# A change to a kernel

A Trainium2 kernel in raw Bass. Each change is traced through the code before it is run; then its result is given, and at the end why.

## The inputs

From the reference program:

~~~python
D_MODEL = 1024
BATCH = 1
SEQ = 256
DEPTH = 2
D_MIX = D_MODEL
D_POOL = D_MIX // 2
POOL_WINDOWS = (2, 4, 8, 16)
N_POOL_GROUPS = len(POOL_WINDOWS)
POOL_GROUP_DIM = D_POOL // N_POOL_GROUPS
D_ATTN = D_MIX - D_POOL
NA_HEAD_DIM = 32
NA_HEADS = D_ATTN // NA_HEAD_DIM
D_IN = D_POOL + 3 * D_ATTN
GRID_W = 64
NA_KH_MAX = 8
NA_KW = 16
D_FF = 4 * D_MODEL
N_EXPERTS = 8
TOP_K = 2
D_FF_EXPERT = (7 * D_MODEL) // 2
MOE_BLOCK = 256
RMS_EPS = 1e-6
N_DENSE = (DEPTH + 1) // 2
N_MOE = DEPTH // 2
kernel_name = 'hybrid_pool_natten_moe_encoder'
_drawn_inputs = setup_inputs
def setup_inputs(seed: int = 0) -> dict:
    key = jax.random.key(seed)
    ks = jax.random.split(key, 17)
    f32 = jnp.float32
    def nrm(k, shape, scale):
        return jax.random.normal(k, shape, f32) * scale
    def gain(k, shape):
        return 1.0 + 0.05 * jax.random.normal(k, shape, f32)
    return {
        'x': nrm(ks[0], (BATCH, SEQ, D_MODEL), 1.0),
        'mix_norm_pre': gain(ks[1], (DEPTH, D_MODEL)),
        'mix_norm_post': gain(ks[2], (DEPTH, D_MODEL)),
        'ffn_norm_pre': gain(ks[3], (DEPTH, D_MODEL)),
        'ffn_norm_post': gain(ks[4], (DEPTH, D_MODEL)),
        'w_in': nrm(ks[5], (DEPTH, D_MODEL, D_IN), D_MODEL ** -0.5),
        'pool_w': nrm(ks[6], (DEPTH, N_POOL_GROUPS, POOL_GROUP_DIM, POOL_GROUP_DIM), POOL_GROUP_DIM ** -0.5),
        'pool_scale': gain(ks[7], (DEPTH, D_POOL)),
        'na_rpb': nrm(ks[8], (DEPTH, NA_HEADS, 2 * NA_KH_MAX - 1, 2 * NA_KW - 1), 0.1),
        'w_out': nrm(ks[9], (DEPTH, D_MIX, D_MODEL), D_MIX ** -0.5),
        'dense_w_gate': nrm(ks[10], (N_DENSE, D_MODEL, D_FF), D_MODEL ** -0.5),
        'dense_w_up': nrm(ks[11], (N_DENSE, D_MODEL, D_FF), D_MODEL ** -0.5),
        'dense_w_down': nrm(ks[12], (N_DENSE, D_FF, D_MODEL), D_FF ** -0.5),
        'moe_router': nrm(ks[13], (N_MOE, D_MODEL, N_EXPERTS), D_MODEL ** -0.5),
        'moe_w_gate': nrm(ks[14], (N_MOE, N_EXPERTS, D_MODEL, D_FF_EXPERT), D_MODEL ** -0.5),
        'moe_w_up': nrm(ks[15], (N_MOE, N_EXPERTS, D_MODEL, D_FF_EXPERT), D_MODEL ** -0.5),
        'moe_w_down': nrm(ks[16], (N_MOE, N_EXPERTS, D_FF_EXPERT, D_MODEL), D_FF_EXPERT ** -0.5),
    }
def setup_inputs(seed=0):
    import zlib
    import numpy as np
    out = dict(_drawn_inputs(seed))
    spreads = {}
    factors = {}
    for name, (base, spread) in spreads.items():
        noise = np.random.default_rng([zlib.crc32(name.encode()), seed]).standard_normal(out[name].shape)
        drawn = base * np.exp(spread * noise) if base else spread * noise
        out[name] = __import__('jax').numpy.asarray(drawn.astype(out[name].dtype))
    for name, factor in factors.items():
        out[name] = (out[name] * factor).astype(out[name].dtype)
    return out
~~~

## The kernel

This version passes the check below. Parts that the changes do not touch are left out, as marked.

~~~python
from contextlib import ExitStack
import concourse.bass as bass
from concourse import mybir
from concourse.alu_op_type import AluOpType as ALU
ACT = mybir.ActivationFunctionType
AX = mybir.AxisListType
F32 = mybir.dt.float32
F32R = mybir.dt.float32r
I32 = mybir.dt.int32
P = 128
D = 1024
DT = D // P
S = 256
NT = S // P
# ... lines 15 to 17 left out
HEADS = 16
HD = 32
ROWS, COLS = 4, 64
QC = 32
WIN = 40
WIN0 = 24
KWIN = 16
RPB_H, RPB_R = 15 * 31, 31
SEEN = 3 * RPB_R + (WIN - 1) + 8 + 1
WORDS = -(-4 * 4 * SEEN // 32) * 32
RW = 3 * RPB_H + SEEN
MASKED = -1e30
EPS = 1e-6
POOL_PAD = 8
FE = 3584
DBLOCKS = 4096 // C4
NE = 8
CAP = 96
PAIR = 64
ITEM_CAP = (CAP, PAIR, CAP, CAP, PAIR, CAP, CAP, PAIR)
ITEM_RANK = (0, 5, 1, 2, 6, 3, 4, 7)
EXTRA = 5
ITEMS = NE + EXTRA
FH = FE // 2
FJ = FH // 4
DJ = D // 4
FT = FH // P
Q = 32
TG = CAP // Q
GROUPS = 8
RING = 3
STAGE = 3
MIX_LOADS = 6
DENSE_LOADS = 3 * DBLOCKS
MOE0 = 2 * MIX_LOADS + DENSE_LOADS
assert 2 * MOE0 % STAGE == 0
UNIT = FE
SLOTS = 12
H_SLOT = 10
EXTRA_SLOTS = 8
def ffn_order(blocks):
    order = [("gate", 0), ("up", 0)]
    for b in range(1, blocks):
        order += [("gate", b), ("down", b - 1), ("up", b)]
    return order + [("down", blocks - 1)]
DENSE = ffn_order(DBLOCKS)
FILL_ENGINE = (0, 1, 0, 0, 0, 1, 0, 1)
FILLS = (FILL_ENGINE.count(0), FILL_ENGINE.count(1))
UNITS = 3 * DT
EXTRA_TURNS = UNITS // EXTRA_SLOTS
HALF_UNITS = DT // 2
BANKS = 2 * TG
PARTS = BANKS - 1
# ... lines 71 to 77 stand in the diff
K_IOTA = 3 * P
K_MASK = K_IOTA + P
K_EDGE = K_MASK + 2 * WIN
K_LT = K_EDGE + 64
K_KEY = K_LT + 64
K_RANK = K_KEY + NE
K_EID = K_RANK + NE
K_CAP = K_EID + NE
K_ZERO = K_CAP + NE
K_EPS = K_ZERO + 2
K_SUM = K_EPS + 1
K_ALL = K_SUM + NE
def mixing_first_load(layer):
    return layer * (MIX_LOADS + DENSE_LOADS)
def hybrid_encoder(nc, x, mix_pre, mix_post, ffn_pre, ffn_post, w_in, pool_w, pool_scale, rpb,
                   w_out, d_gate, d_up, d_down, router, e_gate, e_up, e_down, consts, out):
    with ExitStack() as ctx:
        def sem(name):
            return ctx.enter_context(nc.semaphore(name))
        plan_top = [-(-nc.sbuf_base // 32) * 32]
        def sb(name, shape, dt=F32, over=None, skip=0):
            size = 4
            for n in shape[1:]:
                size *= n
            if over is None:
                at = plan_top[0]
                plan_top[0] += -(-size // 32) * 32
            else:
                at = addr[over] + skip
            addr[name] = at
            return nc.alloc_sbuf_tensor_at(name, shape, dt, offset=at)
        addr = {}
        bias = sb("bias", [P, HEADS * 2 * ROWS * WIN])
        qT = sb("qT", [P, 4, S])
        kT = sb("kT", [P, 4, S])
        vv = sb("vv", [P, NT, C4])
        win_a = sb("win_a", [P, S + 2 * POOL_PAD])
        ring = sb("ring", [P, RING, 8 * C4])
        w_hi = sb("w_hi", [P, STAGE, 8 * C2], F32R)
        w_lo = sb("w_lo", [P, STAGE, 8 * C2], F32R)
        uT = sb("uT", [P, 4, S + 2 * POOL_PAD])
        pt23 = sb("pt23", [P, 2, D])
        h = sb("h", [P, NT, D])
        gpost = sb("gpost", [P, D])
        win_b = sb("win_b", [P, S + 2 * POOL_PAD])
        router_sb = sb("router_sb", [P, DT, Q])
        rows = sb("rows", [8, P])
        cols = sb("cols", [P, 8])
        assert addr["bias"] + 4 * UNIT * H_SLOT <= addr["h"] and addr["win_b"] <= addr["bias"] + 4 * UNIT * (H_SLOT + 1)
        sb("spare", [P, (addr["bias"] + 4 * UNIT * SLOTS - plan_top[0]) // 4])
        hs = sb("hs", [P, NT, D])
        hT_hi = sb("hT_hi", [P, DT, S], F32R)
        hT_lo = sb("hT_lo", [P, DT, S], F32R)
        gpre = sb("gpre", [P, D])
        cst = sb("cst", [P, K_ALL])
        st = sb("st", [P, 64])
        prob = sb("prob", [P, 2, 4, ROWS, COLS])
        poolw = sb("poolw", [P, 4, P])
        ypT_lo = sb("ypT_lo", [P, 4, S], F32R)
        delta = sb("delta", [P, 4, S])
        negmax = sb("negmax", [P, 2, 4])
        sums = sb("sums", [P, 2, 4])
        rinv = sb("rinv", [P, 2, 4])
        rt = sb("rt", [P, 512])
        item_pos = sb("item_pos", [P, NT, ITEMS + 1])
        item_gate = sb("item_gate", [P, NT, ITEMS + 1])
        cur = sb("cur", [P, 3, NT])
        plan = sb("plan", [1, 8], I32)
        order = sb("order", [1, 8], I32)
        assert plan_top[0] <= nc.sbuf_usable_end
        prob_b = sb("prob_b", [P, 2, 4, ROWS, COLS], over="spare")
        assert addr["prob_b"] + 4 * 8 * ROWS * COLS <= addr["hs"]
        pt01 = sb("pt01", [P, 2, D], over="hs")
        assert max(4 * RW, 3 * WORDS) <= 4 * 2 * D
        rwords = [sb("rwords_a", [P, RW], over="pt23"), sb("rwords_b", [P, RW], over="ypT_lo")]
        words0 = [sb(f"words0_{k}", [P, 4 * SEEN], over="pt23", skip=WORDS * k) for k in range(3)]
        words0.append(sb("words0_3", [P, 4 * SEEN], over="ypT_lo"))
        junk = sb("junk", [P, NT, D], over="hT_lo")
        win_c = sb("win_c", [P, S + 2 * POOL_PAD], over="qT")
        win_d = sb("win_d", [P, S + 2 * POOL_PAD], over="qT", skip=2048)
        hT_full = sb("hT_full", [P, DT, S], over="hT_hi")
        lgT = sb("lgT", [P, S], over="poolw", skip=4 * (DT * CAP + TG * DJ))
        ypT_hi = sb("ypT_hi", [P, 4, S], F32R, over="hT_hi")
        yaT_hi = sb("yaT_hi", [P, 4, S], F32R, over="hT_lo")
        yaT_lo = sb("yaT_lo", [P, 4, S], F32R, over="hT_lo", skip=4 * 4 * S)
        dhid_hi = sb("dhid_hi", [P, 4, S], F32R, over="qT")
        dhid_lo = sb("dhid_lo", [P, 4, S], F32R, over="kT")
        dsilu = sb("dsilu", [P, 2, C4], over="vv")
        facc = sb("facc", [P, NT, D], over="prob")
        hid = sb("hid", [P, 2, TG, FJ], over="hT_hi")
        e = hid[:, :, :, :].rearrange("p h s (t r) -> p h s t r", r=Q)
        hidp = sb("hidp", [P, 2, FT, Q], over="hT_hi", skip=4 * 2 * TG * FJ)
        xT = sb("xT", [P, TG, DT, Q], over="poolw")
        y = sb("y", [P, TG, DJ], over="poolw", skip=4 * DT * CAP)
# ... lines 172 to 177 stand in the diff
        ones = cst[:, K_ONE:K_ONE + P]
        iota = cst[:, K_IOTA:K_IOTA + P]
        key_off = cst[:, K_KEY:K_KEY + NE]
        item_rank = cst[:, K_RANK:K_RANK + NE]
        numbers = cst[:, K_EID:K_EID + NE]
        caps = cst[:, K_CAP:K_CAP + NE]
        quad_sum = cst[:, K_SUM:K_SUM + NE]
        mask = cst[:, K_MASK:K_MASK + 2 * WIN].rearrange("p (b j) -> p b j", b=2)
        edge = cst[:, K_EDGE:K_EDGE + 64].rearrange("p (g s e) -> p g s e", g=4, s=2)
        before = cst[:, K_LT:K_LT + 64].rearrange("p (e f) -> p e f", e=NE)
        biasv = bias[:, :].rearrange("p (h b i j) -> p h b i j", h=HEADS, b=2, i=ROWS)
        def query_order(ap):
            v = ap.rearrange("p (r b c) -> p r b c", b=2, r=ROWS)
            a = [list(d) for d in v.ap]
            return bass.AP(v.tensor, v.offset + QC - 1, a[:-1] + [[-1, QC]])
        def token_order(ap):
            v = ap.rearrange("p (n c) -> p n c", c=QC)
            a = [list(d) for d in v.ap]
            return bass.AP(v.tensor, v.offset + QC - 1, a[:-1] + [[-1, QC]])
        def heads_out(part):
            b, m0, m1 = ((0, 0, 4), (1, 0, 2), (1, 2, 4))[part]
            views = [a[:, m0:m1, :].rearrange("p e (r c) -> p (e r) c", r=ROWS)[:, :, QC * b:QC * (b + 1)]
                     for a in (yaT_hi, yaT_lo)]
            return views + [token_order(pd[:, b * C4 + m0 * P:b * C4 + m1 * P])]
        def probs(g):
            return (prob, prob_b)[g // 4][:, g % 2]
        def pt(k):
            t = pt01 if k < 2 else pt23
            return t[:, k % 2, :].rearrange("p (k m q) -> p k m q", k=2, m=4)
        def columns_half(ap, c):
            return ap.rearrange("p (t n) -> p t n", t=DT)[:, :, c * C2:(c + 1) * C2]
        def halves(seq, rows_first):
            out_ = []
            for c in range(2):
                n = 2 * seq + c
                src = ring[:, seq % RING, :]
                hi, lo = w_hi[:, n % STAGE, :], w_lo[:, n % STAGE, :]
                if rows_first:
                    out_.append((src[:, c * 8 * C2:(c + 1) * 8 * C2], hi, lo))
                else:
                    out_.append((columns_half(src, c), hi.rearrange("p (t n) -> p t n", t=DT),
                                 lo.rearrange("p (t n) -> p t n", t=DT)))
            return out_
        def rows_first(seq):
            j = seq % (MIX_LOADS + DENSE_LOADS)
            return 4 <= j < MIX_LOADS or (j >= MIX_LOADS and DENSE[j - MIX_LOADS][0] == "down")
        psum = ctx.enter_context(nc.psum_tensor("psum", [P, 8 * C4], F32))
        pa, pb, pc, pd = (psum[:, 2 * C4 * n:2 * C4 * (n + 1)] for n in range(4))
        half_landed = [sem(f"half_landed{i}") for i in range(2)]
        w_landed = [sem(f"w_landed{i}") for i in range(RING)]
        unit_landed = [sem(f"unit_landed{i}") for i in range(SLOTS)]
        unit_done = sem("unit_done")
# ... lines 230 to 312 left out
        out_landed = sem("out_landed")
        h_parked = sem("h_parked")
        h_back = sem("h_back")
        gpost_back = sem("gpost_back")
        def wait_fill(eng, layer, f):
            n = FILL_ENGINE[f]
            eng.wait_ge((fill_act, fill_dve)[n], FILLS[n] * layer + FILL_ENGINE[:f + 1].count(n))
        def word_buffer(layer, quarter):
            return rwords[quarter % 2] if layer else words0[quarter]
        def load_rwords(eng, layer, quarter):
            n = 4 * layer + quarter
            first = layer * HEADS * RPB_H + 4 * quarter * RPB_H + 7 * RPB_R + RPB_R // 2 - 8
            if layer:
                eng.wait_ge(bias_part, 2 * (n - 1))
            for r in range(ROWS):
                at = first - RPB_R * r - (QC - 1)
                dst = word_buffer(layer, quarter)[QC * r:QC * (r + 1), :]
                if layer:
                    src = bass.AP(rpb.tensor, at, [[1, QC], [1, RW]])
                else:
                    src = bass.AP(rpb.tensor, at, [[1, QC], [RPB_H, 4], [1, SEEN]])
                    dst = dst.rearrange("p (h n) -> p h n", h=4)
                eng.dma_start(dst, src).then_inc(rwords_landed[layer][quarter], 16)
        def window_delta(eng, link, layer, g, bufs):
            w = 2 << g
            src, n = uT[:, g, :], S + 2 * POOL_PAD
            for k in range(g + 1):
                n -= 1 << k
                dst = bufs[k % 2]
                link(eng.tensor_tensor(dst[:, 0:n], src[:, 0:n], src[:, (1 << k):(1 << k) + n], ALU.add))
                src = dst
            at = POOL_PAD - w // 2
            mean = src[:, at:at + S]
            link(eng.tensor_scalar(mean, mean, 1.0 / w, None, ALU.mult))
            ends = bass.AP(src, mean.offset, [list(mean.ap[0]), [S - 8, 2], [1, 8]])
            link(eng.tensor_tensor(ends, ends, edge[:, g], ALU.mult))
            return eng.tensor_tensor(delta[:, g, :], mean, uT[:, g, POOL_PAD:POOL_PAD + S], ALU.subtract)
        MH = 2 * MOE0
        def quad(j):
            return slice(Q * j, Q * (j + 1))
        def bank(half, s):
            return (pa, pb, pc)[s][:, half * C4:half * C4 + FJ]
        def ready_count(i, half, s, groups):
            return i * BANKS + (half * TG + (TG if s == groups - 1 else s + 1))
        def bank_step(s, groups):
            return TG - s if s == groups - 1 else 1
        def bank_count(half, s, groups):
            return half * TG + s + 1 if groups == TG else (1, 3, 5)[2 * half + s]
        def count_step(half, s, groups):
# ... lines 362 to 371 stand in the diff
        down_out = (pd[:, 0:DJ], pd[:, C4:C4 + DJ], pd[:, DJ:2 * DJ])
        comb_out = (pb[:, 0:C4], pb[:, C4:2 * C4], pc[:, 0:C4], pc[:, C4:2 * C4])
        last_out = (pc[:, 0:C4], pc[:, C4:2 * C4], pd[:, 0:C4], pd[:, C4:2 * C4])
        end_out = ((pa[:, 0:DJ], pa[:, C4:C4 + DJ], pb[:, 0:DJ], pb[:, C4:C4 + DJ]),
                   (pc[:, 0:DJ], pc[:, C4:C4 + DJ], pd[:, 0:DJ], pd[:, C4:C4 + DJ]))
        def by_bank(ap):
            return ap.rearrange("p (b n) -> p b n", b=4)
        total = [psum[:, 4 * C4 * t:4 * C4 * (t + 1)].rearrange("p (b n) -> p b n", b=4)[:, :, 0:DJ] for t in range(NT)]
        block = ctx.enter_context(nc.Block())
        @block.sync
        def _(sp):
            sp.dma_start(h[:, :, :], x[0].rearrange("(t p) n -> p t n", p=P)).then_inc(x_landed, 16)
            sp.dma_start(gpre[:, :], mix_pre[0].partition_broadcast(P)).then_inc(gpre0_landed, 16)
            sp.dma_start(ident, consts[:, K_ID:K_ID + P]).then_inc(ident_landed, 16)
            def load(seq, src, tiles):
                if seq >= RING:
                    sp.wait_ge(split_ready, 2 * (seq - RING) + 2)
                dst = ring[:, seq % RING, :].rearrange("p (t n) -> p t n", t=tiles)
                if seq < 2:
                    sp.dma_start(dst[:, :, 0:C2], src[:, :, 0:C2]).then_inc(half_landed[seq], 16)
                    dst, src = dst[:, :, C2:C4], src[:, :, C2:C4]
                if seq == 1:
                    load_rwords(sp, 0, 0)
                sp.dma_start(dst, src).then_inc(w_landed[seq % RING], 16)
                if seq == 0:
                    sp.dma_start(cst[:, P:K_ALL], consts[:, P:K_ALL]).then_inc(cst_landed, 16)
                if seq == 1:
                    load_rwords(sp, 0, 1)
                if seq == 2:
                    load_rwords(sp, 0, 2)
                    load_rwords(sp, 0, 3)
            def by_tile(w):
                return w.rearrange("(t p) n -> p t n", p=P)
            for layer in range(DEPTH):
                s0 = mixing_first_load(layer)
                wi, wo = by_tile(w_in[layer]), by_tile(w_out[layer])
                for j, c in enumerate((1, 2, 3, 0)):
                    load(s0 + j, wi[:, :, c * C4:(c + 1) * C4], DT)
                load(s0 + 4, wo[:, 4:8, :], 4)
                load(s0 + 5, wo[:, 0:4, :], 4)
                if layer == 0:
                    for j, (what, b) in enumerate(DENSE):
                        cut = slice(b * C4, (b + 1) * C4)
                        if what == "down":
                            load(MIX_LOADS + j, by_tile(d_down[0, cut]), 4)
# ... lines 417 to 432 stand in the diff
            sp.wait_ge(delta_dve_ready, DEPTH)
            load_unit(0, zeroth, 1)
            sp.wait_ge(pv_done, GROUPS * DEPTH)
            sp.wait_ge(delta_ready, 3 * DEPTH)
            for u in range(2, 5):
                sp.wait_ge(split_ready, 2 * (MOE0 - 4 + u))
                load_unit(0, zeroth, u)
            for u in range(5, 9):
                sp.wait_ge(half_done, MH - max(7 - u, 0))
                load_unit(0, zeroth, u)
            sp.wait_ge(rms_post, 2 * 3)
            load_unit(0, zeroth, 9)
            sp.wait_ge(h_parked, 16 * NT)
            sp.wait_ge(hs_ready, 2 * 4)
            load_unit(0, zeroth, 10)
            sp.wait_ge(logits_done, 1)
            load_unit(0, zeroth, 11)
            for u in range(SLOTS, UNITS):
                sp.wait_ge(unit_done, TAKEN[u] + 1)
                load_unit(0, zeroth, u)
            sp.wait_ge(order_ready, 1)
# ... lines 454 to 461 stand in the diff
            sp.wait_ge(plan_ready, 1)
            extra = sp.value_load(plan[0:1, 7:8], min_val=0, max_val=EXTRA)
            with sp.Fori(0, EXTRA) as n:
                with sp.If(n < extra):
                    expert = bass.ds(sp.value_load(plan[0:1, bass.ds(n, 1)], min_val=0, max_val=NE - 1), 1)
                    for u in range(UNITS):
                        sp.wait_ge(unit_done, (n + NE) * UNITS + max(u - EXTRA_SLOTS + 1, 0))
                        load_unit(n + NE, expert, u)
            for t in range(NT):
                sp.wait_ge(h_ready, 2 * 3 + t + 1)
                sp.dma_start(out[0, t * P:(t + 1) * P, :], h[:, t, :]).then_inc(out_landed, 16)
            sp.wait_ge(out_landed, 16 * NT)
        @block.gpsimd
        def _(pool):
            steps = [0]
            def link(ins):
                steps[0] += 1
                ins.then_inc(pool_step, 1)
                pool.wait_ge(pool_step, steps[0])
            def load_gpre(n):
                src = (mix_pre if n % 2 == 0 else ffn_pre)[n // 2]
                pool.wait_ge(hs_ready, 2 * n)
                pool.dma_start(gpre[:, :], src.partition_broadcast(P)).then_inc(gpre_landed, 16)
            def load_gpost(n):
                src = (mix_post if n % 2 == 0 else ffn_post)[n // 2]
                if n:
                    pool.wait_ge(h_ready, 2 * n)
                pool.dma_start(gpost[:, :], src.partition_broadcast(P)).then_inc(gpost_landed, 16)
            def build_bias(layer):
                for quarter in range(4):
                    pool.wait_ge(rwords_landed[layer][quarter], 64)
                    for b in range(2):
                        at = word_buffer(layer, quarter)[:, 8 - 8 * b:]
                        words = bass.AP(at.tensor, at.offset,
                                        [list(at.ap[0]), [RPB_H if layer else SEEN, 4], [RPB_R, ROWS], [1, WIN]])
                        m = mask[:, b, :].unsqueeze(1).unsqueeze(1).broadcast_to([P, 4, ROWS, WIN])
                        first = 8 * (quarter // 2) + quarter % 2
                        pool.tensor_tensor(biasv[:, first:first + 7:2, b], words, m, ALU.add).then_inc(bias_part, 1)
                    if layer and quarter < 2:
                        load_rwords(pool, layer, quarter + 2)
            def window_means(layer):
                wait_fill(pool, layer, 6)
                for g in range(3):
                    if g == 2:
                        wait_fill(pool, layer, 7)
                    window_delta(pool, link, layer, g, (win_a, win_b)).then_inc(delta_ready, 1)
                    pool.wait_ge(delta_ready, 3 * layer + g + 1)
            def plan_items():
# ... lines 510 to 621 left out
        def _(pe):
# ... lines 623 to 630 left out
            def open_half(n, dsts, half):
                w = [a.rearrange("p (t n) -> p t n", t=DT) for a in (w_hi[:, half % STAGE, :], w_lo[:, half % STAGE, :])]
                pe.wait_ge(hT_hi_ready, 4 * n + 4)
                for part in range(2):
                    if half == part == 0:
# ... lines 636 to 638 left out
                    for f in range(2):
                        for dt in range(4 * part, 4 * part + 4):
                            mm(dsts[f], w[0][:, dt, f * P:(f + 1) * P], hT_hi[:, dt, :], start=part == f == dt == 0,
                               stop=False, skip_group_check=True)
                for kind, (k, tok) in ((1, (0, hT_lo)), (2, (1, hT_hi))):
                    if kind == 2:
                        pe.wait_ge(split_ready, half + 1)
                    for f in range(2):
                        for dt in range(DT):
                            if kind == 1 and f == 0 and dt % 4 == 0:
                                pe.wait_ge(hT_ready, 4 * n + 3 + dt // 4)
                            ins = mm(dsts[f], w[k][:, dt, f * P:(f + 1) * P], tok[:, dt, :],
                                     start=False, stop=kind == 2 and dt == DT - 1, skip_group_check=True)
# ... lines 652 to 655 left out
            def transposes(n):
                for t in range(NT):
# ... lines 658 to 660 left out
                    for dt in range(DT):
# ... lines 662 to 665 left out
                        ins = pe.transpose(bank[:, dt * P:(dt + 1) * P], hs[:, t, dt * P:(dt + 1) * P], ident)
                        if dt % 4 == 3:
                            ins.then_inc(hs_tp, 1)
            def mixing(layer):
                h0 = 2 * mixing_first_load(layer)
                def fill(f, part):
                    if part == 0 and f >= 2:
                        wait_fill(pe, layer, f - 2)
                    parts = [w.rearrange("p (t n) -> p t n", t=DT) for w in split_half(h0 + f)]
                    dst = pc[:, (f % 2) * C4 + part * C2:(f % 2) * C4 + (part + 1) * C2]
                    for dt in range(DT):
                        tok = (hT_hi[:, dt, :], hT_lo[:, dt, :])
                        if f in (4, 5):
                            still = [a[:, part * P:(part + 1) * P] for a in tok]
                            moving = [w[:, dt, :] for w in parts]
                        else:
                            still = [w[:, dt, part * P:(part + 1) * P] for w in parts]
                            moving = tok
                        ins = product(dst, still, moving, dt == 0, dt == DT - 1)
                    if part == 1:
                        ins.then_inc(half_done, 1)
                def scores(g):
# ... lines 688 to 693 left out
                    for mi in range(2):
                        for ri in range(2):
# ... lines 696 to 699 left out
                            at = ri * C4 + mi * C2
                            ins = mm(pa[:, at:at + ROWS * WIN], q, k, start=True, stop=True)
# ... lines 702 to 765 left out
                for f in range(4):
                    if f == 0:
                        open_half(2 * layer, (pc[:, 0:C2], pc[:, C2:C4]), h0)
                        continue
# ... lines 770 to 800 left out
            def dense():
# ... lines 802 to 822 left out
                for j, (what, b) in enumerate(DENSE):
                    if what == "down" and b == DBLOCKS - 1:
                        last_down(j, b)
                        continue
                    for c in range(2):
                        if what == "down":
                            pe.wait_ge(dhid_ready, 2 * b + c + 1)
                            for t in range(NT):
                                for f in range(2):
                                    for n in range(2):
                                        ins = down(j, b, c, f, t, n)
                        else:
                            parts = [w.rearrange("p (t n) -> p t n", t=DT) for w in split_half(h0 + 2 * j + c)]
                            if b:
                                pe.wait_ge(dsilu_ready if what == "gate" else dprod_ready, 2 * (b - 1) + c + 1)
                            bank = (pc if what == "gate" else pd)[:, c * C4:(c + 1) * C4]
                            if (j, c) == (0, 0):
                                open_half(1, (bank[:, 0:S], bank[:, S:2 * S]), h0)
                                continue
                            for f in range(2):
                                for dt in range(DT):
                                    ins = product(bank[:, f * S:(f + 1) * S], [w[:, dt, f * P:(f + 1) * P] for w in parts],
                                                  (hT_hi[:, dt, :], hT_lo[:, dt, :]), dt == 0, dt == DT - 1)
                        ins.then_inc(half_done, 1)
            def routing():
                pe.wait_ge(router_landed, 16)
                pe.wait_ge(hT_hi_ready, 4 * 3 + 2)
                for half in range(2):
                    if half:
                        pe.wait_ge(hT_ready, 4 * 3 + 2)
                    for j in range(4):
                        dt = 4 * half + j
                        ins = mm(pb[quad(j), 0:S], router_sb[:, dt, :], hT_full[:, dt, :], start=half == 0, stop=half == 1)
                ins.then_inc(logits_done, 1)
                pe.wait_ge(lgT_ready, 1)
                for t in range(NT):
                    ins = mm(pa[:, t * NE:(t + 1) * NE], lgT[:, t * P:(t + 1) * P], quad_sum, start=True, stop=True)
                ins.then_inc(logits_tp, 1)
                pe.wait_ge(sel0_ready, 1)
                sel0 = rt[:, 70:72]
                mm(pa[:, C4:C4 + 1], tri, sel0[:, 0:1], start=True, stop=True)
                mm(pa[:, C4 + 1:C4 + 2], ones, sel0[:, 0:1], start=True, stop=False)
                mm(pa[:, C4 + 1:C4 + 2], tri, sel0[:, 1:2], start=False, stop=True).then_inc(count0_done, 1)
                gather(0, TG)
                pe.wait_ge(sel_ready, 1)
                sel = rt[:, 16:32].rearrange("p (t e) -> p t e", t=NT)
                mm(pb[:, C4:C4 + NE], tri, sel[:, 0], start=True, stop=True)
                mm(pb[:, C4 + NE:C4 + 2 * NE], ones, sel[:, 0], start=True, stop=False)
                mm(pb[:, C4 + NE:C4 + 2 * NE], tri, sel[:, 1], start=False, stop=True)
                mm(pb[:, C4 + 2 * NE:C4 + 3 * NE], ones, sel[:, 0], start=True, stop=False)
                mm(pb[:, C4 + 2 * NE:C4 + 3 * NE], ones, sel[:, 1], start=False, stop=True).then_inc(count_done, 1)
            def gather(i, groups):
                pe.wait_ge(pick_ready, i + 1)
# ... lines 876 to 882 stand in the diff
            def combine(i, groups, outs):
                pe.wait_ge(y_act, i + 1)
                pe.wait_ge(spread_ready, i + 1)
                for t in range(NT):
                    for s in range(groups):
                        for j in range(4):
                            ins = mm(outs[j][:, t * DJ:(t + 1) * DJ], spread[quad(j), t, s, :], y[quad(j), s, :],
                                     start=s == 0, stop=s == groups - 1)
                ins.then_inc(comb_done, 1)
            def combine_end(i, groups):
                pe.wait_ge(y_act, i + 1)
                pe.wait_ge(spread_ready, i + 1)
                for t in range(NT):
                    if t:
                        for j in range(2, 4):
                            mm(end_out[t][j], ident, facc[:, t, j * DJ:(j + 1) * DJ], start=True, stop=False,
                               skip_group_check=True)
                    for s in range(groups):
                        for j in range(4):
                            ins = mm(end_out[t][j], spread[quad(j), t, s, :], y[quad(j), s, :],
                                     start=False, stop=s == groups - 1, skip_group_check=True)
                    ins.then_inc(comb_done, 1)
            def sum_so_far(i):
                pe.wait_ge(facc_done, ends(i))
                for t in range(NT):
                    for j in range(4 - 2 * t):
                        mm(end_out[t][j], ident, facc[:, t, j * DJ:(j + 1) * DJ], start=True, stop=False,
                           skip_group_check=True)
            def turn_picks(i, groups, bank):
                pe.wait_ge(pickw_ready, i + 1)
                for t in range(NT):
                    for s in range(groups):
                        ins = pe.transpose(bank[:, t * C4 + s * P:t * C4 + (s + 1) * P], pickw[:, t, s * P:(s + 1) * P],
                                           ident)
# ... lines 917 to 923 stand in the diff
                        at = half * FH + j * FJ
                        ins = mm(bank(half, s)[quad(j)], xT[:, s, dt, :], w[:, at:at + FJ],
                                 start=dt == 0, stop=dt == DT - 1)
                    return ins
                def project_hidden(half, u, tiles, s):
                    for t in tiles:
                        for j in range(4):
                            at = t * D + j * DJ
                            w = units[unit_slot(i, u + at // UNIT)][:, at % UNIT:at % UNIT + DJ]
                            ins = mm(down_out[s][quad(j)], e[:, half, s, t, :], w, start=half == t == 0 and s != 2,
                                     stop=half == 1 and t == FT - 1, skip_group_check=s == 2)
                    return ins
                if not first:
                    pe.wait_ge(facc_done, ends(i) if extra else i)
                if extra:
                    gather(i, groups)
                pe.wait_ge(x_ready, i + 1)
                for dt in range(DT):
                    landed(dt)
                    for half in range(2):
                        for s in range(groups):
                            if first and dt == 0 and (half, s) == (1, 1):
                                pe.wait_ge(slots_ready, 1)
                            ins = project_tokens(dt, dt, half, s)
                            if dt == DT - 1 and (half, s) != (1, groups - 1):
                                ins.then_inc(gate_done, count_step(half, s, groups))
                    ins.then_inc(unit_done, 1)
                    if last and dt == 1:
                        combine(i - 1, before, last_out)
                    if last and dt == 3:
                        pe.wait_ge(facc_done, i + 1)
                        turn_picks(i, groups, pc)
                for dt in range(DT):
                    u = DT + dt
                    landed(u)
                    for half in range(2):
                        for s in range(groups):
                            if dt == 0:
                                pe.wait_ge(silu_done, ready_count(i, half, s, groups))
                            ins = project_tokens(dt, u, half, s)
                            if dt == DT - 1 and (half, s) != (1, groups - 1):
                                ins.then_inc(up_done, count_step(half, s, groups))
                    ins.then_inc(unit_done, 1)
                if not first:
                    pe.wait_ge(y_act, i)
                for v in range(0, DT, 2):
                    half, u = v // HALF_UNITS, 2 * DT + v
                    h0 = 2 * DT + half * HALF_UNITS
                    row = 7 * (v % HALF_UNITS) // 2
                    landed(u)
                    for s in range(groups):
                        if v % HALF_UNITS == 0:
                            pe.wait_ge(e_ready, ready_count(i, half, s, groups))
                        project_hidden(half, h0, range(row, row + 3), s)
                    if v == HALF_UNITS:
# ... lines 979 to 988 left out
                    ins.then_inc(unit_done, 1)
                    if v == HALF_UNITS and not (last or extra):
# ... lines 991 to 994 left out
                    ins.then_inc(unit_done, 1)
# ... lines 996 to 1008 left out
            for i in range(NE):
                g = [ITEM_CAP[n] // Q for n in (max(i - 1, 0), i)] + [ITEM_CAP[i + 1] // Q if i + 1 < NE else TG]
# ... lines 1011 to 1016 left out
        def _(act):
# ... lines 1018 to 1031 left out
            def root(s):
                return act.activation(s, s, ACT.Sqrt, scale=1.0 / D, bias=st[:, 40:41])
# ... lines 1034 to 1039 left out
            def first_norm():
                act.wait_ge(x_landed, 16)
                for t in range(NT):
                    counts["squares"] += 1
                    act.activation(hs[:, t, :], h[:, t, :], ACT.Square, accum_out=st[:, t:t + 1]).then_inc(squares, 1)
# ... lines 1045 to 1065 left out
            def root_of_sums(c):
                act.wait_ge(squares, counts["squares"])
                return act.activation(st[:, c:c + 1], st[:, c:c + 1], ACT.Sqrt, scale=1.0 / D,
                                      bias=st[:, 16 + c:17 + c])
# ... lines 1070 to 1099 left out
            def mixing(layer):
# ... lines 1101 to 1111 left out
                def exps(g):
                    b = g // 4
                    act.wait_ge(negmax_ready, GROUPS * layer + g + 1)
                    for m in range(4):
                        p = probs(g)[:, m, :, WIN0 * b:WIN0 * b + WIN]
                        ins = act.activation(p, p, ACT.Exp, scale=-1.0, bias=negmax[:, g % 2, m:m + 1],
# ... lines 1118 to 1124 left out
                def heads(part, pairs):
                    act.wait_ge(pv_done, GROUPS * layer + pairs)
                    hi, _, src = heads_out(part)
# ... lines 1128 to 1185 left out
            def expert_item(i, groups, first=False, last=False, extra=False):
                if last:
                    spread_in(i, groups, pc, i)
                for half in range(2):
                    for s in range(groups):
                        if (half, s) == (1, groups - 1):
                            act.wait_ge(unit_done, i * UNITS + DT)
# ... lines 1193 to 1198 left out
                act.wait_ge(unit_done, i * UNITS + UNITS)
# ... lines 1200 to 1216 left out
            for i in range(NE):
                expert_item(i, ITEM_CAP[i] // Q, first=i == 0, last=i == NE - 1)
# ... lines 1219 to 1225 left out
        def _(dve):
# ... lines 1227 to 1238 left out
            def split_part(k, part):
                src, hi, lo = halves(k // 2, rows_first(k // 2))[k % 2]
                if rows_first(k // 2):
                    cut = (slice(None), slice(part * 4 * C2, (part + 1) * 4 * C2))
                else:
                    cut = (slice(None), slice(part * 4, (part + 1) * 4))
                dve.wait_ge(hi_ready, k + 1)
                ins = dve.tensor_tensor(lo[cut], src[cut], hi[cut].bitcast(F32), ALU.subtract)
                if part:
# ... lines 1248 to 1251 left out
            def first_norm():
                dve.wait_ge(gpre0_landed, 16)
                for t in range(NT):
                    dve.wait_ge(rms_pre, t + 1)
                    rms_inverse(t)
                    if t == 0:
                        dve.scalar_tensor_tensor(out=hs[:, t, :], in0=h[:, t, :], scalar=st[:, t:t + 1],
                                                 in1=gpre[:, :], op0=ALU.mult, op1=ALU.mult).then_inc(hs_ready, 1)
                        continue
                    for j in range(2):
                        cut = slice(j * C4, (j + 1) * C4)
                        dve.scalar_tensor_tensor(out=hs[:, t, cut], in0=h[:, t, cut], scalar=st[:, t:t + 1],
                                                 in1=gpre[:, cut], op0=ALU.mult, op1=ALU.mult).then_inc(
                            (hs_half, hs_ready)[j], 1)
                def part(t, k):
# ... lines 1267 to 1269 left out
                def lower(t, k):
                    dve.tensor_tensor(hT_lo[part(t, k)], turned(t, k), hT_hi[part(t, k)].bitcast(F32),
# ... lines 1272 to 1274 left out
                for k in range(2):
                    dve.wait_ge(hs_tp, 2 + k + 1)
                    dve.tensor_copy(hT_hi[part(1, k)], turned(1, k)).then_inc(hT_hi_ready, 1)
# ... lines 1278 to 1281 left out
            def tokens_lo(n, t, k):
                part = (slice(None), slice(4 * k, 4 * k + 4), slice(t * P, (t + 1) * P))
                src = (pc, pd)[t][:, k * C4:(k + 1) * C4].rearrange("p (a n) -> p a n", a=4)
                if n == 3:
                    dve.wait_ge(hs_tp, 4 * n + 2 * t + k + 1)
                    dve.tensor_copy(hT_full[part], src).then_inc(hT_ready, 1)
                    return
                dve.wait_ge(hT_hi_ready, 4 * n + 2 * t + k + 1)
                dve.tensor_tensor(hT_lo[part], src, hT_hi[part].bitcast(F32), ALU.subtract).then_inc(hT_ready, 1)
            def residual_part(t, j, c):
                cut = slice(j * C4, (j + 1) * C4)
                return dve.scalar_tensor_tensor(out=h[:, t, cut], in0=hs[:, t, cut], scalar=st[:, c:c + 1],
# ... lines 1294 to 1297 left out
            def norm_pair(n, value):
                dve.wait_ge(gpost_landed, 16 * (n + 1))
                dve.wait_ge(gpre_landed, 16 * (n + 1))
                for t in range(NT):
                    post, pre = 8 + 2 * n + t, 2 * (n + 1) + t
                    base = 2 + 8 * n + 4 * t
                    for j in range(2):
# ... lines 1305 to 1308 left out
                        ins = dve.tensor_tensor(hs[:, t, cut], (pa, pb)[t][:, cut], gpost[:, cut], ALU.mult)
# ... lines 1310 to 1320 left out
                    for j in range(2):
                        cut = slice(j * C4, (j + 1) * C4)
                        dve.scalar_tensor_tensor(out=hs[:, t, cut], in0=h[:, t, cut], scalar=st[:, pre:pre + 1],
# ... lines 1324 to 1327 left out
            def last_norm(value):
                dve.wait_ge(gpost_back, 16)
                dve.wait_ge(h_back, 16)
                for t in range(NT):
                    dve.wait_ge(comb_done, value + t)
                    dve.tensor_tensor(by_bank(hs[:, t, :]), total[t], by_bank(gpost[:, :]), ALU.mult).then_inc(
                        gained, 1)
                for t in range(NT):
# ... lines 1336 to 1338 left out
                    dve.scalar_tensor_tensor(out=h[:, t, :], in0=hs[:, t, :], scalar=st[:, 14 + t:15 + t],
                                             in1=h[:, t, :], op0=ALU.mult, op1=ALU.add).then_inc(h_ready, 1)
            def mixing(layer):
# ... lines 1342 to 1351 left out
                def add_bias(g):
# ... lines 1353 to 1361 left out
                    bs = bias[:, :].rearrange("p (k m b i j) -> p k m b i j", k=4, m=4, b=2, i=ROWS)[:, g % 4, :, b]
# ... lines 1363 to 1373 left out
                def heads(part):
                    dve.wait_ge(yaT_hi_ready, 3 * layer + part + 1)
                    hi, lo, src = heads_out(part)
# ... lines 1377 to 1475 left out
            def make_pick(i, groups):
                n = Q * groups
# ... lines 1478 to 1480 left out
            def make_picks(i, groups):
                at, nxt = [slice(n, n + 1) if isinstance(n, int) else bass.ds(n, 1) for n in (i, i + 1)]
                dve.tensor_copy(cur[:, 0, :], item_pos[:, :, at].rearrange("p t i -> p (t i)"))
                dve.tensor_copy(cur[:, 1, :], item_gate[:, :, at].rearrange("p t i -> p (t i)"))
                dve.tensor_copy(cur[:, 2, :], item_pos[:, :, nxt].rearrange("p t i -> p (t i)")).then_inc(cur_ready, 1)
                dve.wait_ge(cur_ready, i + 2)
                slot = iota[:, 0:Q * groups].rearrange("p (s r) -> p s r", s=groups).unsqueeze(2).broadcast_to(
                    [P, groups, 4, Q])
                for t in range(NT):
                    ins = dve.tensor_scalar(pickw[:, t, 0:groups * P].rearrange("p (s j r) -> p s j r", j=4, r=Q), slot,
# ... lines 1491 to 1497 left out
            def combined(i, outs):
                dve.wait_ge(comb_done, i + 1)
                dve.wait_ge(facc_done, i + 1)
                for j in range(4):
                    part = facc[:, :, j * DJ:(j + 1) * DJ]
                    ins = dve.tensor_tensor(part, part, outs[j].rearrange("p (t n) -> p t n", t=NT), ALU.add)
# ... lines 1504 to 1508 left out
            def hidden(i, half, s, groups):
# ... lines 1510 to 1515 left out
                if (half, s) == (1, groups - 1):
                    dve.wait_ge(unit_done, i * UNITS + 2 * DT)
# ... lines 1518 to 1563 left out
            for i in range(NE):
                if i == NE - 1:
                    dve.wait_ge(plan_ready, 1)
                expert_item(i, ITEM_CAP[i] // Q, ITEM_CAP[i + 1] // Q if i + 1 < NE else TG, first=i == 0,
# ... lines 1568 to 1576 left out
def shape_constants():
# ... lines 1578 to 1596 left out
    c[:, K_SUM:K_SUM + NE] = (p % Q)[:, None] == e[None, :]
# ... lines 1598 to 1621 left out
~~~

## The check

Each version is built for the chip and then run in the instruction-level simulator with its race detector on. The run must end, and the outputs must be finite and agree with the reference within bounds. A version can fail by a data race, a semaphore race, a deadlock, NaN or inf, wrong values, a read of memory that it has not written, or a refusal by the build. The simulator fills memory that was never written with NaN and refuses most reads of bytes that still belong to an earlier tile.

## Change 1, to the kernel above

~~~diff
--- before.py
+++ after.py
@@ -71,7 +71,10 @@
 N_UNITS = NE * UNITS
 SLOT_OF = [n % SLOTS for n in range(N_UNITS - 2)] + [SLOTS - 1, 0]
 assert N_UNITS % SLOTS == 0 and H_SLOT not in SLOT_OF[N_UNITS - SLOTS + H_SLOT:]
-LOADS = [SLOT_OF[:n].count(SLOT_OF[n]) + 1 for n in range(N_UNITS)]
+PAIRED = range(UNITS, N_UNITS - DT)
+FIRST_OF = [n - n % 2 if n in PAIRED else n for n in range(N_UNITS)]
+SIGNALS = [SLOT_OF[n] if FIRST_OF[n] == n else None for n in range(N_UNITS)]
+LOADS = [SIGNALS[:FIRST_OF[n]].count(SLOT_OF[FIRST_OF[n]]) + 1 for n in range(N_UNITS)]
 TAKEN = [max([m for m in range(n) if SLOT_OF[m] == SLOT_OF[n]], default=-1) for n in range(N_UNITS)]
 assert UNITS % EXTRA_SLOTS == 0 and HALF_UNITS * UNIT == FT * D
 K_ID, K_TRI, K_ONE = 0, P, 2 * P
@@ -172,6 +175,7 @@
         pickw = sb("pickw", [P, NT, TG * P], over="poolw", skip=4 * (DT * CAP + TG * DJ))
         pick = sb("pick", [P, NT, CAP], over="poolw", skip=4 * (DT * CAP + TG * DJ + NT * TG * P))
         spread = sb("spread", [P, NT, TG, P], over="gpre")
+        slots_all = sb("slots_all", [P, SLOTS * UNIT], over="bias")
         units = [sb(f"unit{k}", [P, UNIT], over="bias", skip=4 * UNIT * k) for k in range(SLOTS)]
         ident = cst[:, K_ID:K_ID + P]
         tri = cst[:, K_TRI:K_TRI + P]
@@ -362,10 +366,12 @@
             return 1 if groups == TG or half == s == 0 else 2
         def unit_slot(i, u):
             return SLOT_OF[i * UNITS + u] if isinstance(i, int) else u % EXTRA_SLOTS
+        def signal_slot(i, u):
+            return SLOT_OF[FIRST_OF[i * UNITS + u]] if isinstance(i, int) else u % EXTRA_SLOTS
         def unit_loads(i, u):
             if isinstance(i, int):
                 return LOADS[i * UNITS + u]
-            return (i - NE) * EXTRA_TURNS + (SLOT_OF.count(u % EXTRA_SLOTS) + u // EXTRA_SLOTS + 1)
+            return (i - NE) * EXTRA_TURNS + (SIGNALS.count(u % EXTRA_SLOTS) + u // EXTRA_SLOTS + 1)
         def ends(i):
             return i * 2 - 6
         gather_out = (pa[:, 0:DJ], pa[:, C4:C4 + DJ], pa[:, DJ:2 * DJ])
@@ -417,16 +423,17 @@
                         else:
                             w = d_gate if what == "gate" else d_up
                             load(MIX_LOADS + j, by_tile(w[0])[:, :, cut], DT)
-            def load_unit(i, expert, u):
+            def load_unit(i, expert, u, n=1):
                 part, v = u // DT, u % DT
                 if part == 2:
                     src = e_down[0, expert].rearrange("e (h p t) n -> p (e h) (t n)", h=2, p=P)
                     at = v % HALF_UNITS * UNIT
-                    src = src[:, v // HALF_UNITS, at:at + UNIT]
+                    src = src[:, v // HALF_UNITS, at:at + n * UNIT]
                 else:
-                    src = (e_gate, e_up)[part][0, expert].rearrange("e (t p) n -> p (e t) n", p=P)[:, v, :]
+                    src = (e_gate, e_up)[part][0, expert].rearrange("e (b p w) n -> p (e b) (w n)", p=P, w=2)
+                    src = src[:, v // 2, v % 2 * FE:(v % 2 + n) * FE]
                 slot = unit_slot(i, u)
-                sp.dma_start(units[slot][:, :], src).then_inc(unit_landed[slot], 16)
+                sp.dma_start(slots_all[:, slot * UNIT:(slot + n) * UNIT], src).then_inc(unit_landed[slot], 16)
             zeroth = slice(0, 1)
             sp.wait_ge(scored, GROUPS * DEPTH)
             load_unit(0, zeroth, 0)
@@ -454,8 +461,12 @@
             for i in range(1, NE):
                 expert = bass.ds(sp.value_load(order[0:1, i:i + 1], min_val=0, max_val=NE - 1), 1)
                 for u in range(UNITS):
-                    sp.wait_ge(unit_done, TAKEN[i * UNITS + u] + 1)
-                    load_unit(i, expert, u)
+                    n = i * UNITS + u
+                    if FIRST_OF[n] < n:
+                        continue
+                    count = FIRST_OF[n:n + 2].count(n)
+                    sp.wait_ge(unit_done, max(TAKEN[n:n + count]) + 1)
+                    load_unit(i, expert, u, count)
             sp.wait_ge(unit_done, max(n for n in range(N_UNITS) if SLOT_OF[n] == H_SLOT) + 1)
             sp.dma_start(h[:, :, :], out[0].rearrange("(t p) n -> p t n", p=P)).then_inc(h_back, 16)
             sp.dma_start(gpost[:, :], ffn_post[1].partition_broadcast(P)).then_inc(gpost_back, 16)
@@ -876,7 +887,7 @@
                 for s in range(groups):
                     for t in range(NT):
                         for j in range(4):
-                            blocks = hs[:, t, :].rearrange("p (b j a) -> p b j a", j=4, a=Q)[:, :, j, :]
+                            blocks = hs[:, t, :].rearrange("p (b j a w) -> p b w j a", j=4, a=Q, w=2)[:, :, :, j, :]
                             ins = mm(gather_out[s][quad(j)], pick[:, t, Q * s:Q * (s + 1)], blocks,
                                      start=t == 0, stop=t == NT - 1)
                 ins.then_inc(gather_done, 1)
@@ -917,7 +928,7 @@
                 ins.then_inc(spread_tp, 1)
             def expert_item(i, groups, before, after, first=False, last=False, extra=False):
                 def landed(u):
-                    pe.wait_ge(unit_landed[unit_slot(i, u)], unit_loads(i, u) * 16)
+                    pe.wait_ge(unit_landed[signal_slot(i, u)], unit_loads(i, u) * 16)
                 def project_tokens(dt, u, half, s):
                     w = units[unit_slot(i, u)]
                     for j in range(4):
~~~

### Trace

1. Hunks in order.
 - Constants: `PAIRED`, `FIRST_OF` and `SIGNALS` are new, and `LOADS` is redefined.
 - `slots_all`: an SBUF name over `bias` spanning the 12 unit slots.
 - `signal_slot` is added, and the extras' formula in `unit_loads` counts `SIGNALS`.
 - `load_unit`: gains a width `n`, a new row view of `e_gate`/`e_up`, and destination `slots_all`.
 - SP loop for items 1 to 7: skips second members, and waits on a max over `TAKEN`.
 - `gather`: a new column view of `hs`.
 - `landed`: waits on `signal_slot`.

2. Constants by hand. UNITS = 3·8 = 24, N_UNITS = 192, and PAIRED = 24..183. `SLOT_OF` is n % 12, except 190 -> 11 and 191 -> 0. 24 and 12 are even, so each pair starts on an even slot: 24/25 -> 0/1, 34/35 -> 10/11, 182/183 -> 2/3. Does a pair ever cross into a non-adjacent slot? The highest start is slot 10, which covers 10 and 11, so none wraps. The altered entries 190 and 191 are outside PAIRED.

3. Semaphore counts. On slot 0 the signals come at 0, 12, 24, ..., 180, then 191.
 - `LOADS[24]` = 2 + 1 = 3, and `LOADS[25]` uses FIRST_OF 24, so it is also 3 on slot 0.
 - `LOADS[36]` = 4. A middle pair 100/101 is on slot 4: signals 4, 16, ..., 88 make 8, so LOADS is 9 for both.
 - `LOADS[191]` = 16 + 1 = 17.
 - Slot 5 signals at 5 and 17, then 185 (odd slots are silent inside PAIRED), so `LOADS[185]` = 3.
 - Slot 11 signals at 11, 23 and 190, so `LOADS[190]` = 3.
 
 `load_unit` increments `unit_landed[slot]` with slot = `unit_slot(i, u)` of the first member, which is what `signal_slot` names. The counts match.

4. Extras. `SIGNALS.count(k)` is the number of signals slot k received in the main items: slot 0 has 17, slot 1 has 1 and 13 = 2, slot 5 has 3. The extra loop loads one unit at a time with n=1 and signals `u % 8`. The formula gives 18, 19, 20 on slot 0 for u = 0, 8, 16, and 3, 4, 5 on slot 1. Each later extra adds EXTRA_TURNS = 3. `SIGNALS` contains None for second members, which `count` ignores. This agrees.

5. Can two loads on one semaphore be in flight together, as the Trainium skill's DMA page warns, so that a wait of 16·k is met by mixed increments? Load 24 waits for `unit_done` at `max(TAKEN[24:26]) + 1` = 14. The done increment of unit 12 follows PE's `landed(12)`, which waited for that load's full 32. For pair 36/37 the wait is 26, after both `landed(24)` and `landed(25)`, each waiting for 48 on slot 0, so no waiter of the old value remains. At the tail, 184 waits for 173, 190 for 180 and 191 for 181. The last slot-11 occupant, 179, was covered by slot 10's signal, which PE waits for before unit 179. This closes.

6. Overwrite of live weights. The pair DMA writes slots s and s+1 at once. The old occupants are n-12 and n-11, and the wait is for the later, n-10 in count. In the down part printed lines show `landed(u)` at the even unit and two `unit_done` increments; the lines between (979 to 988, 991 to 994) are left out. The first increment guarded the even slot alone before; now both slots wait for the second, a stronger demand on the even one and the same on the odd one. No new exposure.

7. Deadlock? SP stalls at pair n until unit n-11 is consumed. That unit, and all up to n-1, are already issued. For n = 24 all of item 0 is issued and 14 units are needed. At n = 184 the wait is 173, with loads to 183 issued. PE never needs a unit past n-1 to finish n-11. The final H_SLOT wait is 178 + 1 = 179, from unit 178. No cycle appears.

8. SP loop edges. At n = 191 `FIRST_OF[191:193]` has one entry, count 1. At n = 184 the slice is [184, 185], count 1. At 182 it is [182, 182], count 2. At 183 `FIRST_OF[n] < n` skips. Each unit loads exactly once.

9. Addresses. `slots_all` is 12·3584·4 = 172032 bytes from `bias`, exactly what `spare` pads to before `hs`. `units[k]` sits at skip 4·3584·k, so `slots_all[:, slot*UNIT:...]` is the same bytes. `over` takes no new space. Slots 10/11 as a pair also cover the `h` region, but only from item 1 on. Item 0 loads unit 10 after `h_parked`, and `h` is reloaded after unit 178 is done. The assert keeps `h` through `gpost` in slot 10, clear of unit 190 in slot 11.

10. Sources. The down row per half is 14·1024 = 14336 = 4·3584. Pairs start at v%4 of 0 or 2, so 2·3584 ends at 7168 or 14336, within the half. Gate/up: (b p w) = 4·128·2 = 1024, and (w n) merges because w steps 3584. Pair v, v+1 takes 0..7168; a single odd v takes 3584..7168. Does a pair straddle gate and up? The boundary is at u = 8, which is even, so it does not. Each partition receives one 28672-byte run, below 64 KiB, and the 128 descriptors are far below the skill's per-engine limit of 65,535. Source and destination stay in a plain HWDGE copy, with partitions in destination dim 0.

11. The row meaning has changed: unit v, partition q now holds weight row 256·(v//2) + 2q + v%2, formerly 128v + q. Does `xT` follow? `project_tokens` contracts `xT[:, s, dt, :]` with unit dt for gate and up. The new gather view puts at output column (2b+w)·32 + a the feature 256b + 64j + 2a + w, in quadrant j. The lines turning it into `xT` are left out. The old layout placed feature 128b + 32j + a at column 32b + a, and the weights needed it at partition 32j+a of block b; that mapping sends column block 2b+w to dt = 2b+w. The feature at q = 32j+a is then 256b + 2q + w, equal to the weight row. The values pair correctly.

12. Do item 0 and the extras use both halves of this change? Item 0 goes through the same `load_unit` with n=1, and `gather(0, TG)` is the same function; extras call `gather(i, groups)`. Router and combine read `hT_full` and `y`, whose feature orders are untouched. Down rows index the hidden dimension and are unchanged.

13. Legality of the gather operand: partition plus free dims [256,4], [1,2], [2,32], 256 elements for a 256-column output. The SBUF page describes operands as a 4-D tensor layout with partitions from dim 0. Three free steps fit, and all steps stay inside one row: the largest index is 768 + 192 + 62 + 1 = 1023. fp32 is element-aligned. Only the fp32 summation order changes, a rounding effect after routing is decided.

14. Weighing: counts, slot reuse, addresses and the permutation all close. The riskiest new access is the pair write into an odd slot whose own semaphore stays silent; `sp.wait_ge(unit_done, max(TAKEN[n:n + count]) + 1)` together with `landed` on `signal_slot` closes it. The remaining doubt is in left-out lines that might address units or `xT` another way. The forecast is a pass.

Verdict before the run: it passes the check (chance of passing: 90 in 100).

### Result

The version read memory that it had not written, or went out of bounds.

~~~text
RuntimeError: Attempt to read data for sbuf tensor unit0_113 (id: 70) accessed memory that's potentially conflicting with
  - slots_all_112 (line 111, 
~~~

## Trying a fix

The message refuses a read through `unit0_113` (id 70) because its bytes potentially conflict with `slots_all_112`. The text "line 111" belongs to `slots_all_112`, and the message is cut after it. `load_unit` now writes every weight unit through `slots_all`, its changed `sp.dma_start` line, while `project_tokens` and `project_hidden` still read through `units[...]`, separate SBUF tensors made by `sb(f"unit{k}", ...)`. Both names start at `bias` plus the slot's offset, so the addresses agree. The last writer is nevertheless another tensor, and the first read of slot 0 is refused although its data landed. A repair must make writer and readers use one tensor. Separate unit tensors cannot express a pair's single destination, so `units` should become slices of `slots_all`. This one line covers all twelve slots and both printed readers.

~~~diff
--- before.py
+++ after.py
@@ -177,5 +177,5 @@
         spread = sb("spread", [P, NT, TG, P], over="gpre")
         slots_all = sb("slots_all", [P, SLOTS * UNIT], over="bias")
-        units = [sb(f"unit{k}", [P, UNIT], over="bias", skip=4 * UNIT * k) for k in range(SLOTS)]
+        units = [slots_all[:, k * UNIT:(k + 1) * UNIT] for k in range(SLOTS)]
         ident = cst[:, K_ID:K_ID + P]
         tri = cst[:, K_TRI:K_TRI + P]
~~~

Each read of slot k now names the tensor that its load wrote, over the same 3584 columns, for single, paired and extra loads. No space or semaphore count changes. The printed uses only slice two dimensions, which the slices allow; a left-out use needing a tensor handle would fail the build. `h` and `gpost` still share slot 10, but both are reloaded under their own names before their last reads. The row permutation, not yet compared with the reference, is the other risk. A pass is likely. Chance of passing: 90 in 100.

The patched version passed the check.

The pass confirms that one tensor for writer and readers is enough; a chip run was not made. The slices cover the same bytes as the old allocations, so every address, wait and instruction order is unchanged. The patch quiets the ownership check while the program does the same, and it gives up nothing: the paired loads, the silent second signals and the row permutation all stay.

## Why change 1 failed

The deciding rule comes from the message and the check's text: the simulator refuses most reads under one tensor's name of bytes last written under another's, even at equal addresses and after the right wait. In the kernel before the change, the DMA wrote `units[slot][:, :]`, the name that PE reads. On a chip the same addresses would be read after the same waits, so by the code only the checker objects.

The trace in hindsight. Step 9 is where the fault was missed: "`units[k]` sits at skip 4·3584·k, so `slots_all[:, slot*UNIT:...]` is the same bytes." That is true of the bytes, but the step treated equal addresses as sufficient and never asked under which name the bytes were written before the first read. The printed `sb` calls `nc.alloc_sbuf_tensor_at(name, shape, dt, offset=at)` each time, so equal offsets still give distinct tensors. Step 14 carried the omission into the forecast: it put the remaining doubt in left-out lines, while the lines that decide the fault are printed.

Step 5 gives load 24 a wait of 14, and that holds: 14 done increments mean that units 12 and 13 are both finished, which the pair needs. Step 6's "n-10 in count" is that same value, 24 - 10 = 14, for pairs whose old occupants are n-12 and n-11. The permutation in steps 11 to 13 is supported by the patched version, which keeps those lines and passes.

To carry over. When a change adds a second SBUF tensor over existing bytes and moves only the writes to it, check that every reader uses that tensor or a slice of it; matching offsets do not satisfy this simulator's ownership check.
